# A change to a kernel

A Trainium2 kernel in raw Bass. Each change is traced through the code before it is run; then its result is given, and at the end why.

## The inputs

From the reference program:

~~~python
D_MODEL = 1024
BATCH = 1
SEQ = 512
DEPTH = 1
GRID_W = 64
N_HEADS = 16
HEAD_DIM = D_MODEL // N_HEADS
ATTN_WIDTH = N_HEADS * HEAD_DIM
WIN_ROWS = 8
WIN_COLS = 16
Q_COLS = 16
K_COLS = 32
N_CBLK = GRID_W // Q_COLS
LRU_WIDTH = D_MODEL
LRU_BLOCKS = 16
LRU_BLOCK = LRU_WIDTH // LRU_BLOCKS
LRU_C = 8.0
CONV_W = 4
CONV_LEFT = 2
D_FF = 2816
FFN_RES = 0.5
EPS = 1e-6
IN_WIDTH = 2 * LRU_WIDTH + 3 * ATTN_WIDTH + 2 * D_MODEL
DEPTH_2 = 2
HEAD_DIM_2 = 64
SC_WIDTH = 512
SC_TAPS = 3
DA_HEADS = 8
DA_WIDTH = DA_HEADS * HEAD_DIM_2
DA_PAIRS = ((128, 1), (512, 4), (2048, 16))
CC_WIDTH = 512
CC_TAPS = 31
SB_HEADS = 8
SB_WIDTH = SB_HEADS * HEAD_DIM_2
BLOCK_Q = 128
FFN_TAPS = 3
REL_BUCKETS = 32
REL_MAX_DIST = 2048
N_EVEN = (DEPTH_2 + 1) // 2
N_ODD = DEPTH_2 // 2
EVEN_IN = 3 * SC_WIDTH + 3 * DA_WIDTH
EVEN_MIX = SC_WIDTH + DA_WIDTH
ODD_IN = 2 * CC_WIDTH + 3 * SB_WIDTH
ODD_MIX = CC_WIDTH + SB_WIDTH
_drawn_inputs = setup_inputs
def setup_inputs(seed=0):
    out = dict(first_inputs(seed))
    for name, value in second_inputs(seed + 1).items():
        if name != "x":
            out[name + "_2"] = value
    return out
def setup_inputs(seed=0):
    import zlib
    import numpy as np
    out = dict(_drawn_inputs(seed))
    spreads = {}
    factors = {'norm_ffn1': 3.245,
     'norm_mix': 3.57,
     'q_norm': 8.0,
     'k_norm': 8.0,
     'rel_pos_bias': 14.614,
     'norm_ffn2': 13.157,
     'b_cc_2': 133.9,
     'ln_cc_b_2': 200.0,
     'b_ffn_conv_2': 123.933,
     'conv_b': 2.892,
     'norm_g_2': 18.804,
     'rel_bias_2': 63.088,
     'ln_cc_g_2': 64.0}
    for name, (base, spread) in spreads.items():
        noise = np.random.default_rng([zlib.crc32(name.encode()), seed]).standard_normal(out[name].shape)
        drawn = base * np.exp(spread * noise) if base else spread * noise
        out[name] = __import__('jax').numpy.asarray(drawn.astype(out[name].dtype))
    for name, factor in factors.items():
        out[name] = (out[name] * factor).astype(out[name].dtype)
    return out
~~~

## The kernel

This version passes the check below. Parts that the changes do not touch are left out, as marked.

~~~python
from collections import namedtuple
from contextlib import ExitStack
import numpy as np
import concourse.bass as bass
from concourse import mybir
P = 128
SEQ = 512
D = 1024
DT = D // P
FF = 2816
FT = FF // P
EPS = 1e-6
# ... lines 13 to 41 left out
def wait(eng, sem, value):
    if not (isinstance(value, int) and value <= 0):
        eng.wait_ge(sem, value)
def own_wait(eng, held):
    eng.sem_inc(held, 1)
class Stream:
# ... lines 48 to 50 left out
    def __init__(self, dram, bodies, per, K, early=False, extra=None, split=None, first=None, banks=None):
        self.dram, self.bodies, self.per, self.K, self.extra = dram, bodies, per, K, extra
# ... lines 53 to 56 left out
        self.bank = {4: (0, 1, 2, 3), 5: (0, 1, 2, 3, 0), 6: (0, 1, 2, 3, 0, 1), 7: (0, 1, 2, 3, 0, 1, 2)}[per] if banks is None else banks
# ... lines 58 to 61 left out
        Stream.units_before += bodies * per
        Stream.loads_before = [l + bodies * self.raw.count(s) for s, l in enumerate(self.l0)]
    def done(self, i, j):
        return self.n0 + self.per * i + (j + 1)
# ... lines 66 to 75 left out
    def before(self, kind, i, j):
        ring = self.raw if kind == "raw" else self.split
        if kind == "split" and self.extra is not None and isinstance(i, int) and i < 2:
# ... lines 79 to 82 left out
            return self.done(*earlier[-1]) if earlier else self.after_old(kind, slot)
# ... lines 84 to 90 left out
def gated_recurrence_mixer(k, st, t, site):
    bank, S, free, scratch = k.bank, k.S, k.free, k.scratch
    N = st.bodies
# ... lines 94 to 108 left out
    g2 = scratch("m1", "g2", [SEQ])
# ... lines 110 to 123 left out
    M = k.sems("m1_", "evac gab_free zeroed sqk g2 g2p gth gelu qk_stat qk_rs qk_rr qkn conv gates gate_act t2_sqrt lru ix "
# ... lines 125 to 158 left out
    def evac(act, u, j):
# ... lines 160 to 165 left out
        act.wait_ge(S.mm_done, st.done(u, j))
# ... lines 167 to 206 left out
    def act(act, after):
        def body(p, units, tail):
# ... lines 209 to 220 left out
            for n in range(2):
                wait(act, M.hsum, p)
                act.wait_ge(M.evac, PER * p + (2 + n))
                act.activation(sqk[:, n], qk[:, n], ACT.Square).then_inc(M.sqk, 1)
# ... lines 225 to 238 left out
            act.activation(g2[:], gr[:], ACT.Square).then_inc(M.g2, 1)
# ... lines 240 to 249 left out
            act.activation(g2[:], g2[:], ACT.Tanh, scale=GELU_C).then_inc(M.gth, 1)
# ... lines 251 to 306 left out
        both = prob[:, s % 2].rearrange("p (b n) -> p b n", b=2)
# ... lines 308 to 333 left out
    def dve_scaled(dve, j):
        dve.wait_ge(S.mm_done, st.done(0, j))
        dve.wait_ge(S.rstd_done, site.norm + 1)
        src, by = bank[FIRST_BANK[j]][:], k.rstd_mix[:]
# ... lines 338 to 463 left out
    def v_ready(pe):
        return lambda f: pe.wait_ge(S.v_ready, site.v0 + f + 1)
# ... lines 466 to 533 left out
    def pool(pool):
        def body(p):
# ... lines 536 to 545 left out
            pool.wait_ge(M.g2, p + 1)
            own_wait(pool, k.held_pool)
            pool.tensor_scalar(g2[:], g2[:], 0.044715, 1.0, ALU.mult, ALU.add).then_inc(M.g2p, 1)
            pool.wait_ge(M.g2p, 2 * p + 1)
            pool.tensor_tensor(g2[:], g2[:], gr[:], ALU.mult).then_inc(M.g2p, 1)
            pool.wait_ge(M.gth, p + 1)
            own_wait(pool, k.held_pool)
            pool.tensor_scalar(g2[:], g2[:], 1.0, None, ALU.add).then_inc(M.gelu, 1)
            pool.wait_ge(M.gelu, 2 * p + 1)
            wait(pool, M.hsum, p)
            pool.tensor_tensor(g2[:], g2[:], gr[:], ALU.mult).then_inc(M.gelu, 1)
# ... lines 557 to 568 left out
            pool.tensor_tensor(y1[:], y1[:], g2[:], ALU.mult).then_inc(M.y1, 1)
# ... lines 570 to 577 left out
STICK_UNITS = (("a", 0), ("g", 0), ("a", 1), ("g", 1), ("q", 0), ("k", 0), ("v", 0), ("a", 2), ("g", 2), ("q", 1), ("k", 1),
# ... lines 579 to 584 left out
def conv_attention_mixer(k, st, t, site):
    bank, S, scratch = k.bank, k.S, k.scratch
    N, PER = st.bodies, st.per
# ... lines 588 to 626 left out
    def evac(act, u, j):
# ... lines 628 to 631 left out
        act.wait_ge(S.mm_done, st.done(u, j))
# ... lines 633 to 747 left out
    def dve_scaled(dve, j):
        dve.wait_ge(S.mm_done, st.done(0, j))
        dve.wait_ge(S.rstd_done, site.norm + 1)
        dst, src, by = (qk[:, 0], qk[:, 1], vT[:], gb[:], gc[:], xa[:])[j], bank[FIRST_BANK[j]][:], k.rstd_mix[:]
# ... lines 752 to 868 left out
    def v_ready(pe):
        return lambda f: pe.wait_ge(S.v_ready, site.v0 + f + 1)
# ... lines 871 to 942 left out
def stick_mixer(k, st, t, site):
    bank, S, scratch, col = k.bank, k.S, k.scratch, k.col
# ... lines 945 to 963 left out
    before = scratch("m3", "before", [P])
# ... lines 965 to 976 left out
    def unit_done(role, p):
        n = at_unit[role, p]
        return st.done(n // 4, n % 4)
    def out_of(role, p):
        return unit_bank(at_unit[role, p])[:]
    def sp(sp):
# ... lines 983 to 986 left out
        with sp.Fori(1, st.bodies) as i:
            for j in range(4):
                k.load_unit(sp, st, i, j)
    def act(act, after):
# ... lines 991 to 998 left out
        def gp_high(p):
# ... lines 1000 to 1002 left out
            if p >= 2:
                act.wait_ge(S.mm_done, unit_done("c", p - 2))
                act.wait_ge(M.gp_lo, p - 1)
            act.activation(gpH[:, p % 2], gp[:, p % 2], ACT.Copy).then_inc(M.gp_hi, 1)
        def take_q(p):
            act.wait_ge(S.mm_done, unit_done("q", p))
            wait(act, M.scores, 8 * p)
            act.activation(qk[:, 0], out_of("q", p), ACT.Copy).then_inc(M.ev_q, 1)
        def take_v(p):
            act.wait_ge(S.mm_done, unit_done("v", p))
# ... lines 1013 to 1131 left out
        for n in range(4):
            act.wait_ge(M.ln_c, n + 1)
            wait(act, M.ln_var, n - 1)
            act.activation(ln_sq[:, n % 2], cv[:, n], ACT.Square).then_inc(M.ln_sq, 1)
# ... lines 1136 to 1154 left out
    def dve(dve, after):
# ... lines 1156 to 1160 left out
        def scaled(role, p, dst, done):
            dve.wait_ge(S.mm_done, unit_done(role, p))
            dve.wait_ge(S.rstd_done, site.norm + 1)
            dve.tensor_tensor(dst, out_of(role, p), k.rstd_mix[:], ALU.mult).then_inc(done, 1)
# ... lines 1165 to 1178 left out
        def gp_low(p):
            dve.wait_ge(M.gp_hi, p + 1)
            if p >= 2:
                dve.wait_ge(S.mm_done, unit_done("c", p - 2))
# ... lines 1183 to 1197 left out
        def with_pe_taps(p):
            dve.wait_ge(S.mm_done, unit_done("c", p))
# ... lines 1200 to 1338 left out
    def pe(pe, c, after):
        taken = {"g": M.ev_g, "a": M.ev_a, "q": M.ev_q, "k": M.ev_k, "v": M.ev_v, "c": M.ev_c}
        def unit(n):
# ... lines 1342 to 1353 left out
            pe.wait_ge(S.lo_done, st.done(n // 4, n % 4))
# ... lines 1355 to 1361 left out
            last.then_inc(S.mm_done, 1)
# ... lines 1363 to 1413 left out
        for n in range(4):
            last = pe.transpose(bank[3][:, P * n:P * n + P], k.rstd_mix[:, P * n:P * n + P], k.ident[:])
# ... lines 1416 to 1503 left out
def build(nc, t):
# ... lines 1505 to 1515 left out
    GU3 = Stream(t["w_up_2a"], FT // 2, 4, 8, extra=26, first=(2, 3, None, None))
    DN3 = Stream(t["w_down_2a"], 4, 4, 11)
    IN3 = Stream(t["w_in_odd_2"], len(STICK_UNITS) // 4, 4, 8, extra=8, split=(2, 3, 0, 1), first=(0, 1, None, None))
    OUT3 = Stream(t["w_out_odd_2"], 2, 4, 8, early=True, split=(2, 3, 0, 1))
    GU4 = Stream(t["w_up_2b"], FT // 2, 4, 8, extra=18, first=(2, 3, None, None))
    DN4 = Stream(t["w_down_2b"], 4, 4, 11, split=(0, 1, 2, 1))
    with ExitStack() as ctx:
# ... lines 1523 to 1531 left out
        xT = at("xT", [DT, SEQ], 0)
# ... lines 1533 to 1536 left out
        rstd_mix = at("rstd_mix", [SEQ], RAW + 5120)
# ... lines 1538 to 1543 left out
        ones = at("ones", [P], o + 256)
# ... lines 1545 to 1555 left out
        square = at("square", [2, SEQ], T0 + 2048)
# ... lines 1557 to 1559 left out
        rstd = at("rstd", [SEQ], T0 + 4608)
        ssq = at("ssq", [SEQ], T0 + 5120)
# ... lines 1562 to 1564 left out
        extras = {n: (at(f"extraH{n}", [2, 1024], H0 + n * SEQ, F32R), at(f"extraL{n}", [2, 1024], L0 + n * SEQ, F32R))
                  for n in (26, 8, 18)}
        regions = {}
        def free(which, tile):
            regions[which] = [[H0 + tile * SEQ, H0 + (tile + 14) * SEQ], [L0 + tile * SEQ, L0 + (tile + 14) * SEQ], [T0, TOP]]
        def scratch(which, name, shape, dt=F32):
            n = 1
            for s in shape:
                n *= s
            n = -(-n // 8) * 8
            for r in regions[which]:
                if r[0] + n <= r[1]:
                    r[0] += n
                    return at(f"{which}_{name}", shape, r[0] - n, dt)
            raise AssertionError((name, regions[which]))
        bank = [ctx.enter_context(nc.psum_tensor(f"bank{b}", [P, 512], F32)) for b in range(8)]
        def sems(prefix, names):
            return Names(**{n: ctx.enter_context(nc.semaphore(prefix + n)) for n in names.split()})
        S = sems("", "consts gains hi_done lo_done mm_done sq_done ssq_done sq2_done ssq2_done stat_done rs_done rstd_done"
                     " uh_done u_ready vf_done vh_done v_ready gate_ev silu_done conv_done prod_done ah_done"
                     " a_ready proj_ev x_upd post_t down_t small out_done acc_done lam_exp held_dve held_pool"
                     " part_done part_ev part_sq part_sum part_stat part_rs part_rstd part_g part_t part_x")
        x_loaded = [ctx.enter_context(nc.semaphore(f"x_loaded{n}")) for n in range(4)]
        raw_loaded = [ctx.enter_context(nc.semaphore(f"raw_loaded{s}")) for s in range(5)]
        block = ctx.enter_context(nc.Block())
        def col(name, n=0):
            return cols[:, COLS[name] + n:COLS[name] + n + 1]
        def colr(name, n):
            return cols[:, bass.ds(COLS[name] + n, 1)] if not isinstance(n, int) else col(name, n)
        def colat(buf, first, n):
            return buf[:, first + n:first + n + 1] if isinstance(n, int) else buf[:, bass.ds(first + n, 1)]
        def tile_of(buf, n):
            return buf[:, n] if isinstance(n, int) else buf[:, bass.ds(n, 1)].rearrange("p a n -> p (a n)")
# ... lines 1598 to 1615 stand in the diff
        def split_at(st, i, j):
            slot = st.slot(i, j)
            if slot is None:
                return tuple(x[:, j - 2] for x in extras[st.extra])
            return tuple(w[:, slot * st.K * P:(slot + 1) * st.K * P] for w in (wH, wL))
        def load_unit(sp, st, i, j):
            wait(sp, S.lo_done, st.before("raw", i, j))
            src = st.dram[st.per * i + j] if isinstance(i, int) else \
                st.dram[bass.ds(st.per * i + j, 1)].rearrange("u p n -> p (u n)")
            sp.dma_start(raw_at(st, j), src).then_inc(raw_loaded[st.raw[j]], 16)
        def split_hi(act, st, i, j):
            wait(act, S.mm_done, st.before("split", i, j))
            act.wait_ge(raw_loaded[st.raw[j]], st.loaded(i, j))
            act.activation(split_at(st, i, j)[0], raw_at(st, j), ACT.Copy).then_inc(S.hi_done, 1)
        def split_lo(dve, st, i, j):
            dve.wait_ge(S.hi_done, st.done(i, j))
            w_h, w_l = split_at(st, i, j)
            dve.tensor_tensor(w_l, raw_at(st, j), w_h.bitcast(F32), ALU.subtract).then_inc(S.lo_done, 1)
        def products(pe, st, i, j, out, rhs, k0, ks, start, stop):
            xh, xl = rhs
            for k in ks:
                w_h, w_l = (w[:, k * P:(k + 1) * P] for w in split_at(st, i, j))
                pe.matmul(out, w_h, xh[:, k0 + k], start=start and k == ks[0], stop=False)
                pe.matmul(out, w_h, xl[:, k0 + k], start=False, stop=False)
                last = pe.matmul(out, w_l, xh[:, k0 + k], start=False, stop=stop and k == ks[-1])
            return last
        def unit_product(pe, st, i, j, out, rhs, k0, start, stop, ready=None):
            pe.wait_ge(S.lo_done, st.done(i, j))
            if ready is None:
                products(pe, st, i, j, out, rhs, k0, range(st.K), start, stop).then_inc(S.mm_done, 1)
                return
            for k in range(st.K):
                ready(k)
                last = products(pe, st, i, j, out, rhs, k0, (k,), start and k == 0, stop and k == st.K - 1)
            last.then_inc(S.mm_done, 1)
# ... lines 1651 to 1666 stand in the diff
            st = site.st
            for k in range(st.K):
                pe.wait_ge(S.u_ready, site.u0 + k + 1)
                last = []
                for j, out in enumerate(outs):
                    if k == 0:
                        pe.wait_ge(S.lo_done, st.done(0, j))
                    last.append(products(pe, st, 0, j, out, (H, L), site.u, (k,), k == 0, k == st.K - 1))
                if k == site.stat_after:
                    column_sum(pe, c, site.stat_bank, site.post is not None)
# ... lines 1677 to 1690 stand in the diff
            act.activation(rs[:], bank[on][:], ACT.Ln, bias=eps_col[:]).then_inc(S.rs_done, 1)
            act.wait_ge(S.rs_done, c.norms + 1)
            act.activation(dst[:], rs[:], ACT.Exp, scale=-0.5).then_inc(S.rstd_done, 1)
            c.norms += 1
        def scaled_hi(act, site, n):
            act.activation(tile_of(H, site.u + n), tile_of(xT, n), ACT.Copy, scale=site.gain(n)).then_inc(S.uh_done, 1)
        def scaled_lo(dve, site, n):
            dve.wait_ge(S.uh_done, site.u0 + 1 + n)
            dve.scalar_tensor_tensor(tile_of(L, site.u + n), tile_of(xT, n), site.gain(n),
                                     tile_of(H, site.u + n).bitcast(F32), ALU.mult, ALU.subtract).then_inc(S.u_ready, 1)
        def enter_act(act, c, site):
            st = site.st
            for j in (2, 3):
                split_hi(act, st, 0, j)
            if site.post is None:
# ... lines 1706 to 1719 stand in the diff
            for j in (2, 3):
                split_lo(dve, st, 0, j)
            if site.post is None:
                return
            b = 8 * c.posts
            def add_square2(n):
                dve.wait_ge(S.sq2_done, b + n + 1)
                if n > 1:
                    dve.wait_ge(S.ssq2_done, 7 * c.posts + n - 1)
                dve.tensor_tensor(ssq[:], square[:, 0] if n == 1 else ssq[:], square[:, n % 2], ALU.add)\
                   .then_inc(S.ssq2_done, 1)
            dve.wait_ge(S.rstd_done, site.norm)
            for n in range(DT + 1):
                if n < DT:
                    wait(dve, S.x_upd, b + n - 1)
                    dve.scalar_tensor_tensor(hf[:, n % 2], mixT[:, site.mix + n], site.post(n), rstd[:], ALU.mult,
                                             ALU.mult).then_inc(S.post_t, 1)
                    dve.wait_ge(S.post_t, b + n + 1)
# ... lines 1738 to 1748 stand in the diff
                act.activation(H[:, site.v + n], hf[:, n % 2], ACT.Copy).then_inc(S.vh_done, 1)
        def normal_dve(dve, site, lo, hi):
            def low(n):
                dve.wait_ge(S.vh_done, site.v0 + n + 1)
                dve.tensor_tensor(L[:, site.v + n], hf[:, n % 2], H[:, site.v + n].bitcast(F32), ALU.subtract)\
                   .then_inc(S.v_ready, 1)
            dve.wait_ge(S.rstd_done, site.norm + 1)
            for n in range(lo, hi):
                wait(dve, S.v_ready, site.v0 + n - 1 if n >= 2 else 0)
                dve.scalar_tensor_tensor(hf[:, n % 2], xT[:, n], site.gain(n), site.rstd[:], ALU.mult,
                                         ALU.mult).then_inc(S.vf_done, 1)
                if n > lo:
                    low(n - 1)
            low(hi - 1)
        def ffn_bank(i, j):
            return bank[4 + j] if isinstance(i, int) and i == 0 else bank[j]
        def ffn_pe(pe, c, site):
            st, f0 = site.st, FT * c.ffns
            first_products(pe, c, site, [ffn_bank(0, j)[:] for j in range(site.lead)])
            for j in range(site.lead, 4):
                unit_product(pe, st, 0, j, ffn_bank(0, j)[:], (H, L), site.u, True, True)
                if j == 1:
                    column_sum(pe, c, site.stat_bank, False)
            for j in range(4):
# ... lines 1773 to 1778 stand in the diff
                    unit_product(pe, st, i, j, ffn_bank(i, j)[:], (H, L), site.u, True, True)
            c.ffns += 1
        def ffn_act(act, c, site, ab, conv, after):
            st, f0, v0 = site.st, FT * c.ffns, FT * c.convs
            def gate(i, b):
                act.wait_ge(S.gate_ev, f0 + 2 * i + b + 1)
                if not isinstance(i, int) or i > 0:
                    act.wait_ge(S.prod_done, f0 + 2 * i + b - 1)
                if conv is None:
                    act.activation(silu_g[:, b], gate_s[:, b], ACT.Silu).then_inc(S.silu_done, 1)
                else:
                    w, bb = conv
                    act.activation(silu_g[:, b], gate_s[:, b], ACT.Identity, scale=colr(w, 2 * FT + 2 * i + b),
                                   bias=colr(bb, 2 * i + b)).then_inc(S.acc_done, 1)
                    act.wait_ge(S.conv_done, 2 * (v0 + 2 * i + b + 1) if isinstance(i, int)
                                else 2 * (v0 + b + 1) + 4 * i)
                    act.activation(silu_g[:, b], silu_g[:, b], ACT.Silu).then_inc(S.silu_done, 1)
            def up(i, b):
                act.wait_ge(S.prod_done, f0 + 2 * i + b + 1)
                act.activation(tile_of(H, ab + 2 * i + b), prod[:, b], ACT.Copy).then_inc(S.ah_done, 1)
            gate(0, 0)
            up(0, 0)
            def body(i, ip):
                split_hi(act, st, i, 0)
                gate(ip, 1)
                split_hi(act, st, i, 1)
                up(ip, 1)
                split_hi(act, st, i, 2)
                gate(i, 0)
                split_hi(act, st, i, 3)
                up(i, 0)
            if site.lead == 4:
# ... lines 1811 to 1818 left out
            with act.Fori(2, st.bodies) as i:
                body(i, i - 1)
            split_hi(act, after, 0, 0)
            gate(st.bodies - 1, 1)
            split_hi(act, after, 0, 1)
            up(st.bodies - 1, 1)
            c.ffns += 1
            c.convs += conv is not None
        def ffn_dve(dve, c, site, ab, conv, after):
            st, f0, v0 = site.st, FT * c.ffns, FT * c.convs
            def gate(i, b):
                if isinstance(i, int) and i == 0:
                    dve.wait_ge(S.rstd_done, site.norm + 1)
                else:
                    if conv is None:
                        dve.wait_ge(S.silu_done, f0 + 2 * i + b - 1)
                    else:
                        dve.wait_ge(S.acc_done, v0 + 2 * i + b - 1)
                dve.wait_ge(S.mm_done, st.done(i, 2 * b))
                dve.tensor_tensor(gate_s[:, b], ffn_bank(i, 2 * b)[:], rstd[:], ALU.mult).then_inc(S.gate_ev, 1)
            def taps(i, b):
                if conv is None:
                    return
                w, _ = conv
                acc0 = v0 + b + 1
# ... lines 1844 to 1850 left out
            def product(i, b):
                dve.wait_ge(S.silu_done, f0 + 2 * i + b + 1)
                dve.wait_ge(S.mm_done, st.done(i, 2 * b + 1))
# ... lines 1854 to 1889 left out
            with dve.Fori(2, st.bodies) as i:
                body(i, i - 1)
            i = st.bodies - 1
# ... lines 1893 to 1895 left out
            taps(i, 1)
            split_lo(dve, after, 0, 1)
            product(i, 1)
            low(i, 1)
            c.ffns += 1
            c.convs += conv is not None
        def proj_start(pe, st, j, ab, ks):
            pe.wait_ge(S.lo_done, st.done(0, j))
            products(pe, st, 0, j, bank[j][:], (H, L), ab, ks, True, False)
        def proj_pe(pe, c, st, ab, ready, late, nxt):
            upm = 2 if st.K == 11 else 1
            p0 = 8 * c.projs
            def body(i, first):
                for j in range(4):
                    m, part = j // upm, j % upm
                    per = 4 // upm
                    if part == 0 and not first:
                        pe.wait_ge(S.proj_ev, p0 + per * i + (m + 1 - per))
                    if first and late is not None:
                        for k in late:
                            if j == 0:
                                ready(k)
                            last = products(pe, st, 0, j, bank[m][:], (H, L), ab, (k,), False, k == late[-1])
                        last.then_inc(S.mm_done, 1)
                    else:
                        unit_product(pe, st, i, j, bank[m][:], (H, L), ab + part * st.K, part == 0, part == upm - 1,
                                     (lambda k: ready(part * st.K + k)) if first and m == 0 else None)
            if late is None:
                pe.wait_ge(S.prod_done, FT * c.ffns - 1)
            body(0, True)
            with pe.Fori(1, st.bodies - (1 if nxt.st is None else 0)) as i:
                body(i, False)
# ... lines 1928 to 1935 stand in the diff
            return (lastH[:], lastL[:]) if j == 3 else split_at(st, i, j)
        def parts_pe(pe, c, st, ab):
            i = st.bodies - 1
            def stat(h):
                pe.wait_ge(S.part_sum, 2 * h + 2)
                pe.matmul(bank[4][:, HALVES[h]], ones[:], ssq[:, HALVES[h]], start=True, stop=True)\
                  .then_inc(S.part_stat, 1)
            for h, cols_h in enumerate(HALVES):
                for m in range(2):
                    if h == 0:
                        pe.wait_ge(S.proj_ev, 8 * c.projs + 2 * i + m - 1)
                    out = bank[2 * h + m][:, cols_h]
                    for j in (2 * m, 2 * m + 1):
                        if h == 0:
                            pe.wait_ge(S.lo_done, st.done(i, j))
                        w_h, w_l = last_split(st, i, j)
                        for k in range(st.K):
                            f = (j % 2) * st.K + k
                            wk = slice(k * P, (k + 1) * P)
                            pe.matmul(out, w_h[:, wk], H[:, ab + f, cols_h], start=f == 0, stop=False)
                            pe.matmul(out, w_h[:, wk], L[:, ab + f, cols_h], start=False, stop=False)
                            last = pe.matmul(out, w_l[:, wk], H[:, ab + f, cols_h], start=False, stop=f == FT - 1)
                    last.then_inc(S.part_done, 1)
                    if h == 1 and m == 0:
                        stat(0)
            stat(1)
        def parts_act(act, c, st, nxt):
            i, q = st.bodies - 1, c.projs + 1
            at_mix = lambda n: mixT[:, nxt.mix + n]
            def scaled(n, cols_t):
                act.activation(at_mix(n)[:, cols_t], at_mix(n)[:, cols_t], ACT.Copy, scale=nxt.post(n))\
                   .then_inc(S.part_g, 1)
            for j in range(4):
                if j == 3:
                    act.wait_ge(S.mm_done, st.n0)
                    act.wait_ge(raw_loaded[st.raw[j]], st.loaded(i, j))
                    act.activation(lastH[:], raw_at(st, j), ACT.Copy).then_inc(S.hi_done, 1)
                else:
                    split_hi(act, st, i, j)
                if j == 1:
                    act.wait_ge(S.proj_ev, 8 * c.projs + 2 * i)
                    square_tile(act, q, DT - 3, at_mix(DT - 3), 1)
            act.wait_ge(S.sq_done, 8 * q + DT - 2)
            for n in range(DT - 2):
                scaled(n, slice(0, SEQ))
# ... lines 1981 to 1987 stand in the diff
                    act.wait_ge(S.part_sq, 2 * h + m + 1)
                    scaled(DT - 2 + m, cols_h)
                act.wait_ge(S.part_stat, h + 1)
                act.activation(rs[:, cols_h], bank[4][:, cols_h], ACT.Ln, bias=eps_col[:]).then_inc(S.part_rs, 1)
                act.wait_ge(S.part_rs, h + 1)
                act.activation(rstd[:, cols_h], rs[:, cols_h], ACT.Exp, scale=-0.5).then_inc(S.part_rstd, 1)
        def parts_dve(dve, c, st, nxt):
            i, q = st.bodies - 1, c.projs + 1
            for j in range(4):
                if j == 3:
                    dve.wait_ge(S.hi_done, st.done(i, j))
                    dve.tensor_tensor(lastL[:], raw_at(st, j), lastH[:].bitcast(F32), ALU.subtract).then_inc(S.lo_done, 1)
                else:
                    split_lo(dve, st, i, j)
                if j == 1:
                    dve.wait_ge(S.mm_done, st.done(i - 1, 3))
                    dve.tensor_tensor(mixT[:, nxt.mix + DT - 3], bank[1][:], rstd[:], ALU.mult).then_inc(S.proj_ev, 1)
                    add_square(dve, q, DT - 4, 0)
            add_square(dve, q, DT - 3, 1)
            for h, cols_h in enumerate(HALVES):
                for m in range(2):
                    dve.wait_ge(S.part_done, 2 * h + m + 1)
                    dve.tensor_tensor(mixT[:, nxt.mix + DT - 2 + m, cols_h], bank[2 * h + m][:, cols_h], rstd[:, cols_h],
# ... lines 2011 to 2017 stand in the diff
                dve.wait_ge(S.part_g, DT - 2 + 2 * h + 2)
                dve.wait_ge(S.part_rstd, h + 1)
                by = rstd[:, cols_h]
                by = bass.AP(tensor=by.tensor, offset=by.offset, ap=[by.ap[0], [0, 2], by.ap[-1]])
                for n in range(DT // 2):
                    both = slice(2 * n, 2 * n + 2)
                    mixed = mixT[:, nxt.mix + 2 * n:nxt.mix + 2 * n + 2, cols_h]
                    dve.tensor_tensor(mixed, mixed, by, ALU.mult).then_inc(S.part_t, 1)
                    dve.wait_ge(S.part_t, 4 * h + n + 1)
                    dve.tensor_tensor(xT[:, both, cols_h], xT[:, both, cols_h], mixed, ALU.add).then_inc(S.part_x, 1)
        def proj_act(act, c, st, nxt, meanwhile):
            upm = 2 if st.K == 11 else 1
            per = 4 // upm
            q, p0 = c.projs + 1, 8 * c.projs
            act.preload_act_table_set(NORM_TABLES)
            def squares(i, j):
                if j % upm == upm - 1:
                    m = j // upm
# ... lines 2036 to 2042 stand in the diff
                        square_tile(act, q, n, tile_of(mixT, nxt.mix + n), m % 2)
            for j in range(4):
                if j >= st.early:
                    split_hi(act, st, 0, j)
                if j >= 2:
                    squares(0, j - 2)
            def body(i, before):
                for j in range(4):
                    split_hi(act, st, i, j)
                    squares(before if j < 2 else i, (j - 2) % 4)
            body(1, 0)
            if meanwhile is not None:
                meanwhile()
            if st.bodies > 2:
                with act.Fori(2, st.bodies - (nxt.st is None)) as i:
                    body(i, i - 1)
            if nxt.st is None:
                parts_act(act, c, st, nxt)
                return
            split_hi(act, nxt.st, 0, 0)
            squares(st.bodies - 1, 2)
            split_hi(act, nxt.st, 0, 1)
            if nxt.post is None or st.K == 11:
                squares(st.bodies - 1, 3)
            else:
                act.wait_ge(S.mm_done, st.done(st.bodies - 1, 3))
                square_tile(act, q, DT - 1, bank[per - 1][:], 1)
            c.projs += 1
        def proj_dve(dve, c, st, scale, nxt, meanwhile):
            upm = 2 if st.K == 11 else 1
            per = 4 // upm
            q = c.projs + 1
            ffn_rstd = st.K == 11
            def take(i, j):
# ... lines 2077 to 2080 left out
                dve.wait_ge(S.mm_done, st.done(i, j))
                src = bank[m][:]
                if nxt.post is not None and ffn_rstd:
                    dve.tensor_tensor(tile_of(mixT, nxt.mix + n), src, rstd[:], ALU.mult).then_inc(S.proj_ev, 1)
                elif nxt.post is not None:
                    dve.tensor_copy(tile_of(mixT, nxt.mix + n), src).then_inc(S.proj_ev, 1)
                else:
                    x_m = tile_of(xT, n)
                    if ffn_rstd:
                        dve.tensor_tensor(hf[:, m], src, rstd[:], ALU.mult).then_inc(S.down_t, 1)
                        dve.wait_ge(S.down_t, DT * c.downs + n + 1)
                        src = hf[:, m]
                    dve.scalar_tensor_tensor(x_m, src, scale, x_m, ALU.mult, ALU.add).then_inc(S.proj_ev, 1)
                if not (isinstance(i, int) and i == 0 and m == 0):
                    if nxt.post is None:
                        scaled_lo(dve, nxt, n - 1)
                    add_square(dve, q, n - 1, (m + 1) % 2)
            for j in range(4):
                if j >= st.early:
                    split_lo(dve, st, 0, j)
                if j >= 2:
                    take(0, j - 2)
            def body(i, before):
                for j in range(4):
                    split_lo(dve, st, i, j)
                    take(before if j < 2 else i, (j - 2) % 4)
            body(1, 0)
            if meanwhile is not None:
                meanwhile()
            if st.bodies > 2:
                with dve.Fori(2, st.bodies - (1 if nxt.st is None else 0)) as i:
                    body(i, i - 1)
            if nxt.st is None:
                parts_dve(dve, c, st, nxt)
                return
            split_lo(dve, nxt.st, 0, 0)
            take(st.bodies - 1, 2)
            split_lo(dve, nxt.st, 0, 1)
            if nxt.post is None:
                take(st.bodies - 1, 3)
                scaled_lo(dve, nxt, DT - 1)
                add_square(dve, q, DT - 1, 1)
            elif ffn_rstd:
# ... lines 2124 to 2133 stand in the diff
        k = Names(bank=bank, S=S, free=free, scratch=scratch, sems=sems, load_unit=load_unit, split_hi=split_hi,
                  split_lo=split_lo, split_at=split_at, unit_product=unit_product, first_products=first_products, proj_start=proj_start,
                  normal_act=normal_act, normal_dve=normal_dve, H=H, L=L, HL=(H, L), rstd_mix=rstd_mix, tile_of=tile_of,
                  colat=colat, colr=colr, col=col, hbg=hbg, sp2=sp2, nsp4=nsp4, qg=qg, eps_col=eps_col, ident=ident,
                  heads1=heads1, ones_half=ones_half, held_dve=S.held_dve, held_pool=S.held_pool)
        mixers = (gated_recurrence_mixer(k, IN1, t, in1), conv_attention_mixer(k, IN2, t, in2), stick_mixer(k, IN3, t, in3))
        phases = [
            ("ffn", gu1, 8, None), ("proj", DN1, 8, 0.5, in1, None), ("mix", in1, 0, OUT1), ("proj", OUT1, 0, 1.0, gu2, 0),
            ("ffn", gu2, 0, None), ("proj", DN2, 0, 0.5, in2, None), ("mix", in2, 1, OUT2), ("proj", OUT2, 22, None, gu3, 1),
            ("ffn", gu3, 8, 0), ("proj", DN3, 8, None, in3, None), ("mix", in3, 2, OUT3), ("proj", OUT3, 8, None, gu4, 2),
            ("ffn", gu4, 0, 1), ("proj", DN4, 0, None, end, None),
        ]
        def conv_cols(layer):
            return None if layer is None else (f"w_ffn_conv_2@{layer}", f"b_ffn_conv_2@{layer}")
        for layer in range(2):
            COLS[f"w_ffn_conv_2@{layer}"] = COLS["w_ffn_conv_2"] + 66 * layer
            COLS[f"b_ffn_conv_2@{layer}"] = COLS["b_ffn_conv_2"] + 22 * layer
        @block.sync
        def _(sp):
            sp.dma_start(cols[:, 0:DT], t["cols"][:, 0:DT]).then_inc(S.gains, 16)
            for n in range(4):
                sp.dma_start(xT[:, 2 * n:2 * n + 2], t["xT"][:, 2 * n:2 * n + 2]).then_inc(x_loaded[n], 16)
                if n == 0:
                    load_unit(sp, GU1, 0, 0)
            for j in range(1, 4):
                load_unit(sp, GU1, 0, j)
            sp.dma_start(cols[:, DT:N_COLS], t["cols"][:, DT:N_COLS]).then_inc(S.consts, 16)
            sp.dma_start(ident[:], t["ident"]).then_inc(S.consts, 16)
            sp.dma_start(heads1[:], t["heads1"]).then_inc(S.consts, 16)
            for n, (kind, *rest) in enumerate(phases):
                if kind == "mix":
                    mixers[rest[1]].sp(sp)
                else:
# ... lines 2167 to 2169 left out
                    with sp.Fori(1, st.bodies) as i:
                        for j in range(4):
                            load_unit(sp, st, i, j)
            for n in range(DT):
                both, cols_h = slice(2 * (n % 4), 2 * (n % 4) + 2), HALVES[n // 4]
                sp.wait_ge(S.part_x, n + 1)
                sp.dma_start(t["out"][:, both, cols_h], xT[:, both, cols_h]).then_inc(S.out_done, 16)
            sp.wait_ge(S.out_done, 16 * DT)
        @block.scalar
        def _(act):
# ... lines 2180 to 2193 left out
            for n in range(DT):
                square_tile(act, 0, n, xT[:, n], n % 2)
# ... lines 2196 to 2206 left out
        def _(dve):
# ... lines 2208 to 2228 left out
                for n in range(15, 1, -2):
                    then(dve.scalar_tensor_tensor(acc_, acc_, 1.0 / n, s2, ALU.add, ALU.mult))
                then(dve.scalar_tensor_tensor(acc_, acc_, 1.0, s_, ALU.add, ALU.mult))
                then(dve.tensor_scalar(acc_, acc_, 4.0, None, ALU.mult))
                then(dve.tensor_scalar(neg, neg, 0.0, 2.0, ALU.max, ALU.mult))
                then(dve.tensor_tensor(out_, neg, acc_, ALU.add))
                then(dve.tensor_scalar(k.nsp4[:], sp2[:], -2.0, None, ALU.mult))
                assert steps[0] == SMALL
            then(dve.memset(ones[:], 1.0 / D))
            then(dve.memset(ones_half[:], 1.0 / HALF_W))
            then(dve.memset(eps_col[:], EPS))
            assert steps[0] == MEMSETS
            dve.wait_ge(S.gains, 16)
            for n in range(DT):
                dve.wait_ge(x_loaded[n // 2], 16)
                scaled_lo(dve, gu1, n)
                if n == 1:
                    split_lo(dve, GU1, 0, 0)
            split_lo(dve, GU1, 0, 1)
            for n in range(DT):
                add_square(dve, 0, n, n % 2)
            enter_dve(dve, c, gu1)
            for n, (kind, *rest) in enumerate(phases):
                if kind == "ffn":
                    ffn_dve(dve, c, rest[0], rest[1], conv_cols(rest[2]), phases[n + 1][1])
                elif kind == "proj":
                    proj_dve(dve, c, rest[0], rest[2], rest[3], small_constants if n == 1 else None)
                    if rest[3].st is not None:
                        enter_dve(dve, c, rest[3])
                else:
                    mixers[rest[1]].dve(dve, rest[2])
        @block.tensor
# ... lines 2261 to 2267 stand in the diff
                elif kind == "proj":
                    if rest[4] is None:
                        proj_pe(pe, c, rest[0], rest[1], lambda f: pe.wait_ge(S.a_ready, FT * (c.ffns - 1) + f + 1), None,
                                rest[3])
                    else:
                        mixer = mixers[rest[4]]
                        proj_pe(pe, c, rest[0], rest[1], mixer.y_ready(pe), mixer.late, rest[3])
                else:
                    mixers[rest[1]].pe(pe, c, rest[2])
        @block.gpsimd
        def _(pool):
            c = Tally()
            for kind, *rest in phases:
                if kind == "mix":
                    mixers[rest[1]].pool(pool)
INPUTS = ("xT", "cols", "ident", "heads1", "win_mask", "gate_w", "rpb", "rel_bias_2", "dist_onehot", "dist_add", "before",
          "w_ffn1_gu", "w_ffn1_down", "w_in", "w_out", "w_ffn2_gu", "w_ffn2_down", "w_in_even_2", "w_out_even_2", "w_up_2a",
          "w_down_2a", "w_in_odd_2", "w_out_odd_2", "w_up_2b", "w_down_2b")
def shape_constants():
    heads1 = np.zeros((P, P), np.float32)
    heads1[:64, :64] = heads1[64:, 64:] = 1.0 / 64
    win = np.full((P, 3, 256), NEG, np.float32)
    for n in (0, 1, 3):
        for c in range(16):
            qc = 16 * n + c
            first = min(max(qc - 8, 0), GRID_W - 16)
            for kc in range(first, first + 16):
                at = (kc - KSTART[n]) * ROWS
                win[c * ROWS:(c + 1) * ROWS, MASK_OF[n], at:at + ROWS] = 0.0
    onehot = np.zeros((32, DIST), np.float32)
    add = np.full((8, DIST), NEG, np.float32)
    for y in range(DIST):
# ... lines 2300 to 2307 left out
    before = np.where(np.arange(P)[None, :] < np.arange(P)[:, None], 0.0, NEG).astype(np.float32)
# ... lines 2309 to 2312 left out
def laid_out(x):
# ... lines 2314 to 2332 left out
    out["xT"] = np.ascontiguousarray(x["x"][0].T.reshape(DT, P, SEQ).swapaxes(0, 1))
# ... lines 2334 to 2375 left out
~~~

## The check

Each version is built for the chip and then run in the instruction-level simulator with its race detector on. The run must end, and the outputs must be finite and agree with the reference within bounds. A version can fail by a data race, a semaphore race, a deadlock, NaN or inf, wrong values, a read of memory that it has not written, or a refusal by the build. The simulator fills memory that was never written with NaN and refuses most reads of bytes that still belong to an earlier tile.

## Change 1, to the kernel above

~~~diff
--- before.py
+++ after.py
@@ -1598,18 +1598,18 @@
         def gain(name, first):
             return lambda n: colr(name, first + n)
         def site(st, u, norm, u0, by, lead, stat_bank, stat_after, rstd, post=None, mix=None, v=None, v0=None, y=None,
-                 scratch=None):
+                 scratch=None, squares_last=False):
             return Names(st=st, u=u, norm=norm, u0=u0, gain=by, lead=lead, stat_bank=stat_bank, stat_after=stat_after,
-                         rstd=rstd, post=post, mix=mix, v=v, v0=v0, y=y, scratch=scratch)
+                         rstd=rstd, post=post, mix=mix, v=v, v0=v0, y=y, scratch=scratch, squares_last=squares_last)
         g2 = "norm_g_2"
         gu1 = site(GU1, 0, 0, 0, gain("norm_ffn1", 0), 1, 3, None, rstd)
         in1 = site(IN1, 0, 1, 8, gain("norm_mix", 0), 2, 4, 2, rstd_mix, v=8, v0=0, y=0, scratch=16)
         gu2 = site(GU2, 22, 2, 16, gain("norm_ffn2", 0), 2, 3, 2, rstd)
         in2 = site(IN2, 22, 3, 24, gain(g2, 0), 2, 4, 2, rstd_mix, v=0, v0=8, y=22, scratch=8)
-        gu3 = site(GU3, 0, 5, 32, gain(g2, 16), 4, 3, 6, rstd, post=gain(g2, 8), mix=0)
-        in3 = site(IN3, 0, 7, 40, gain(g2, 32), 4, 2, 6, rstd_mix, post=gain(g2, 24), mix=0, y=8,
-                   scratch=16)
-        gu4 = site(GU4, 22, 9, 48, gain(g2, 48), 4, 3, 6, rstd, post=gain(g2, 40), mix=22)
+        gu3 = site(GU3, 0, 5, 32, gain(g2, 16), 4, 3, None, rstd, post=gain(g2, 8), mix=0, squares_last=True)
+        in3 = site(IN3, 0, 7, 40, gain(g2, 32), 4, 2, 7, rstd_mix, post=gain(g2, 24), mix=0, y=8,
+                   scratch=16, squares_last=True)
+        gu4 = site(GU4, 22, 9, 48, gain(g2, 48), 4, 3, None, rstd, post=gain(g2, 40), mix=22, squares_last=True)
         end = site(None, None, 10, None, None, None, None, None, rstd, post=gain(g2, 56), mix=22)
         def raw_at(st, j):
             return raw[:, st.raw[j] * st.K * P:(st.raw[j] + 1) * st.K * P]
@@ -1651,16 +1651,22 @@
         class Tally:
             def __init__(self):
                 self.norms = self.sums = self.sums2 = self.posts = self.ffns = self.convs = self.projs = self.downs = 0
-        def keep_busy(pe, times, on):
-            for _ in range(times):
-                pe.matmul(bank[on][:, 0:P], ones[:], ones[:], start=True, stop=True)
+        def adds(q):
+            return 8 * q - max(0, min(q, 7) - 4)
+        def post_sum(pe, c, on):
+            pe.wait_ge(S.ssq_done, adds(c.sums) + 7)
+            pe.matmul(bank[on][:], ones[:], ssq[:], start=True, stop=False)
+            c.sums += 1
+            pe.wait_ge(S.sq_done, 8 * c.sums)
+            pe.matmul(bank[on][:], ones[:], square[:, 1], start=False, stop=True).then_inc(S.stat_done, 1)
+            c.norms += 1
         def column_sum(pe, c, on, pool_sum):
             if pool_sum:
                 c.sums2 += 1
                 pe.wait_ge(S.ssq2_done, 7 * c.sums2)
             else:
                 c.sums += 1
-                pe.wait_ge(S.ssq_done, 8 * c.sums)
+                pe.wait_ge(S.ssq_done, adds(c.sums))
             pe.matmul(bank[on][:], ones[:], ssq[:], start=True, stop=True).then_inc(S.stat_done, 1)
             c.norms += 1
         def first_products(pe, c, site, outs):
@@ -1677,14 +1683,14 @@
             for l in last:
                 l.then_inc(S.mm_done, 1)
         def square_tile(act, q, m, src, odd):
-            wait(act, S.ssq_done, 8 * q + m - 1)
+            wait(act, S.ssq_done, adds(q) + m - 1)
             act.activation(square[:, odd], src, ACT.Square).then_inc(S.sq_done, 1)
         def add_square(dve, q, m, odd):
             dve.wait_ge(S.sq_done, 8 * q + 1 + m)
             if isinstance(m, int) and m == 0:
                 dve.tensor_copy(ssq[:], square[:, odd]).then_inc(S.ssq_done, 1)
             else:
-                dve.wait_ge(S.ssq_done, 8 * q + m)
+                dve.wait_ge(S.ssq_done, adds(q) + m)
                 dve.tensor_tensor(ssq[:], ssq[:], square[:, odd], ALU.add).then_inc(S.ssq_done, 1)
         def root(act, c, on, dst):
             act.wait_ge(S.stat_done, c.norms + 1)
@@ -1706,14 +1712,19 @@
                 root(act, c, site.stat_bank, site.rstd)
                 return
             root(act, c, 4, rstd)
+            def square2(n):
+                wait(act, S.ssq2_done, 7 * c.posts + max(1, n - 2) if n >= 2 else 0)
+                act.activation(square[:, n % 2], xT[:, n], ACT.Square).then_inc(S.sq2_done, 1)
             for n in range(DT):
                 act.wait_ge(S.x_upd, 8 * c.posts + n + 1)
                 scaled_hi(act, site, n)
-                wait(act, S.ssq2_done, 7 * c.posts + max(1, n - 2) if n >= 2 else 0)
-                act.activation(square[:, n % 2], xT[:, n], ACT.Square).then_inc(S.sq2_done, 1)
-            c.posts += 1
+                if not site.squares_last:
+                    square2(n)
             for i, j in ((1, 0), (1, 1)):
                 split_hi(act, st, i, j)
+            for n in range(DT if site.squares_last else 0):
+                square2(n)
+            c.posts += 1
             root(act, c, site.stat_bank, site.rstd)
         def enter_dve(dve, c, site):
             st = site.st
@@ -1738,11 +1749,13 @@
                     dve.tensor_tensor(xT[:, n], xT[:, n], hf[:, n % 2], ALU.add).then_inc(S.x_upd, 1)
                 if n >= 1:
                     scaled_lo(dve, site, n - 1)
-                if n >= 2:
+                if n >= 2 and not site.squares_last:
                     add_square2(n - 1)
-            c.posts += 1
             for i, j in ((1, 0), (1, 1)):
                 split_lo(dve, st, i, j)
+            for n in range(1, DT if site.squares_last else 1):
+                add_square2(n)
+            c.posts += 1
         def normal_act(act, site, lo, hi):
             for n in range(lo, hi):
                 act.wait_ge(S.vf_done, site.v0 + n + 1)
@@ -1773,6 +1786,8 @@
                 if j == site.stat_bank:
                     pe.wait_ge(S.rs_done, site.norm + 1)
                 unit_product(pe, st, 1, j, ffn_bank(1, j)[:], (H, L), site.u, True, True)
+                if j == 0 and site.squares_last:
+                    column_sum(pe, c, site.stat_bank, True)
             with pe.Fori(2, st.bodies) as i:
                 for j in range(4):
                     pe.wait_ge(S.prod_done if j % 2 else S.gate_ev, f0 + 2 * i + (j // 2 - 1))
@@ -1928,8 +1943,7 @@
             if nxt.st is None:
                 parts_pe(pe, c, st, ab)
             elif nxt.post is not None:
-                column_sum(pe, c, 4, False)
-                keep_busy(pe, 18, 7)
+                post_sum(pe, c, 4)
             c.projs += 1
         HALVES = (slice(0, HALF_T), slice(HALF_T, SEQ))
         def last_split(st, i, j):
@@ -1981,7 +1995,7 @@
             for h, cols_h in enumerate(HALVES):
                 for m in range(2):
                     act.wait_ge(S.part_ev, 2 * h + m + 1)
-                    act.wait_ge(S.ssq_done, 8 * q + DT - 3 + m)
+                    act.wait_ge(S.ssq_done, adds(q) + DT - 3 + m)
                     act.activation(square[:, m, cols_h], at_mix(DT - 2 + m)[:, cols_h], ACT.Square)\
                        .then_inc(S.part_sq, 1)
                 for m in range(2):
@@ -2011,7 +2025,7 @@
                                       ALU.mult).then_inc(S.part_ev, 1)
                 for m in range(2):
                     dve.wait_ge(S.part_sq, 2 * h + m + 1)
-                    dve.wait_ge(S.ssq_done, 8 * q + DT - 2)
+                    dve.wait_ge(S.ssq_done, adds(q) + DT - 2)
                     wait(dve, S.part_sum, 2 * h + m)
                     dve.tensor_tensor(ssq[:, cols_h], ssq[:, cols_h], square[:, m, cols_h], ALU.add)\
                        .then_inc(S.part_sum, 1)
@@ -2036,7 +2050,7 @@
                     n = per * i + m
                     act.wait_ge(S.proj_ev, p0 + 1 + n)
                     if nxt.post is None:
-                        wait(act, S.ssq_done, 8 * q + n - 1)
+                        wait(act, S.ssq_done, adds(q) + n - 1)
                         scaled_hi(act, nxt, n)
                         act.activation(square[:, m % 2], tile_of(xT, n), ACT.Square).then_inc(S.sq_done, 1)
                     else:
@@ -2124,10 +2138,9 @@
                 add_square(dve, q, DT - 2, 0)
                 dve.wait_ge(S.mm_done, st.done(st.bodies - 1, 3))
                 dve.tensor_tensor(mixT[:, nxt.mix + DT - 1], bank[per - 1][:], rstd[:], ALU.mult).then_inc(S.proj_ev, 1)
-                add_square(dve, q, DT - 1, 1)
             else:
                 add_square(dve, q, DT - 2, 0)
-                add_square(dve, q, DT - 1, 1)
+                dve.wait_ge(S.mm_done, st.done(st.bodies - 1, 3))
                 dve.tensor_copy(mixT[:, nxt.mix + DT - 1], bank[per - 1][:]).then_inc(S.proj_ev, 1)
             c.downs += ffn_rstd and nxt.post is None
             c.projs += 1
@@ -2261,7 +2274,6 @@
         def _(pe):
             c = Tally()
             pe.wait_ge(S.small, MEMSETS)
-            keep_busy(pe, 24, 0)
             for kind, *rest in phases:
                 if kind == "ffn":
                     ffn_pe(pe, c, rest[0])
~~~

### Trace

1. The hunks in order.
- `site` gains `squares_last`. gu3 and gu4 get `stat_after=None`, in3 gets 7, and all three set the flag.
- `keep_busy` goes. `adds(q)` and `post_sum` arrive (bank 4, `ssq`, `square[:, 1]`), and `column_sum` waits on `adds`.
- `square_tile` and `add_square` use `adds(q)`.
- `enter_act` and `enter_dve` move the second squares and their adds behind the splits of (1,0) and (1,1), and `c.posts += 1` moves to the end.
- `ffn_pe` puts the column sum after unit (1,0).
- `proj_pe` calls `post_sum`. The parts code and `squares` use `adds`.
- `proj_dve` drops the last `add_square` in both post branches, and the K=8 branch waits on `mm_done` before copying from its bank.
- The first `keep_busy(pe, 24, 0)` goes.

2. Does `adds` match the real count? Norm groups are q=0 at the start, then DN1=1, OUT1=2, DN2=3, OUT2=4, DN3=5, OUT3=6, DN4=7. Groups 4, 5 and 6 now add seven tiles. `adds` gives 32, 39, 46, 53 for q=4..7. Real totals: 4·8=32, then +7 each: 39, 46, 53. Equal.

3. PE tally. gu1, in1, gu2 and in2 use the non-post sum, with waits `adds(1..4)` = 8, 16, 24, 32. `post_sum` at sums=4 waits 32+7=39, then sums=5 and `sq_done` 40. The next waits are 46 and 48, then 53 and 56. Group 4 ends its squares at 8·4+8=40. The counts agree, and each call raises `stat_done` and `c.norms` once.

4. Does DN4's parts code hold? `square_tile(act, q, DT-3, ...)` at q=7 waits 53+4. The late tiles wait for 53+5 and 53+6. The whole-tile adds 0..5 reach 59 = 53+6, so `adds(q) + DT - 2` is met. No hang here.

5. `post_sum` data. The first matmul reads `ssq` once tiles 0..6 are added. The second reads `square[:, 1]`, tile 7's slot: K=8 passes 1, and K=11 has m=1. Tile 7's square waits `adds(q)+6`, so tile 5 in the same slot has been added. Flags are start=True then start=False over the same 512 columns of bank 4; the first sets the written bits and the second adds. The sum covers eight tiles.

6. Who overwrites those operands next? ACT's `root(act, c, 4, rstd)` waits `stat_done`, raised by the second matmul. The Trainium skill's TensorE page says matmuls complete in program order, so the first has ended too. ACT's `square2(0)` comes after that root. DVE's first new write of `ssq` waits `sq2_done`, hence is after it also. DVE's last read of `square[:, 0]` precedes `ssq_done` 39, which the PE waited on.

7. Rewriting `rstd`. In the K=11 branch DVE reads `rstd` for mixT tile 7 and raises `proj_ev`. ACT squares that tile only after `proj_ev`, and root follows through `sq_done` and `stat_done`. Closed. In K=8 the copy does not read `rstd`.

8. Second squares, by hand, with posts=0. n=0 and 1 go free; n=2 and 3 wait 1; n=4 waits 2; n=7 waits 5. Add 1 reads both slots, add 2 slot 0, add 5 slot 1. So n=4 overwrites slot 0 after add 2, and n=7 overwrites slot 1 after add 5. DVE adds 1..7 give seven increments, matching `7 * c.sums2`. `c.posts` now rises after both loops, so bases are unchanged. ACT has already waited for every `x_upd`, so xT is final.

9. Can the later squares form a cycle? ACT: scaled_hi 0..7, split_hi (1,0), (1,1), squares, root. DVE: updates and scaled_lo, split_lo (1,0), (1,1), adds. Neither split needs a second square. PE for gu3: first products, unit (1,0) on `lo_done`, then `column_sum` on `ssq2_done` 7, then (1,1), (1,2), and for j=3 `rs_done` 6. Unit (1,2) needs a split after root, and root needs only the sum already issued. No cycle. The full `before("split", ...)` is left out, but GU3's first slots 2 and 3 differ from those body 1 starts with, and a wait on body 0's `mm_done` would be met before the sum as well.

10. in3 at k=7. `last` holds the k=7 matmuls, issued before `column_sum`, and `then_inc(S.mm_done, 1)` goes onto them, so `mm_done` may rise before the sum ends. Does a consumer then overwrite `ssq` or `square`? ACT's mixer code comes after root; DVE's `scaled` waits `rstd_done` 8. Other early writes of the stick mixer are left out; no printed one precedes that wait.

11. Stat banks. For gu3 the sum goes to bank 3 after unit (1,0) in bank 0; the copy out of bank 3 by DVE precedes its seventh add, which the sum waits on. ACT's read of bank 3 is before the first root. Unit (1,3) waits `rs_done`. For in3, bank 2 stays the stat bank, as DN3 uses banks 0 and 1.

12. The K=8 tail, OUT2 and OUT3. ACT waits `mm_done` and does `square_tile(act, q, DT - 1, bank[per - 1][:], 1)`. DVE now waits only for the same `mm_done` and copies from bank 3. Formerly `add_square(dve, q, DT - 1, 1)` waited for ACT's square first. So ACT and DVE may read the same bank and quadrants together. The Trainium skill's PSUM page counts this as a collision on silicon, reads against reads included. It is a real hazard. Neither access writes bank 3; whether the check's detector flags two reads is not shown by the printed lines.

13. mixT tile 7 after that copy: DVE reads it at n=7 of the enter loop, behind the later waits on `x_upd` and `post_t`. The copy keeps its place there. The removed `keep_busy` wrote banks 7 and 0 only, with no increments; the `S.small` wait stays and still covers `ones`. Operands of the new matmuls are fp32 SBUF into PSUM, 512 columns, one bank: legal.

14. Weighing. Counts, tallies, slot reuse and order all close. The one exposed place is the unordered ACT and DVE read of bank 3 at the end of OUT2 and OUT3, which would be B if the detector counts two reads as a bank conflict. As a memory race it lacks a write. The riskiest new access, the PE read of `square[:, 1]`, is closed by `pe.wait_ge(S.sq_done, 8 * c.sums)` and by root's wait on `stat_done`. The forecast is a pass, with B the main alternative.

Verdict before the run: it passes the check (chance of passing: 66 in 100).

### Result

The version failed with a data race.

~~~text
PsumBankConflict: PSUM bank conflict (core 0): Activation READ(bank3) and the earlier DVE READ(bank3) both use PSUM bank 3, partitions 0-31, and nothing orders them: the earlier instruction is DVE instruction #1094 and engine Activation is only synchronized with DVE instructions through #1091.
Prior Instruction I-5378 : DVE TensorCopy wait:S[mm_done]>=216 out=[dt.float32@mixT_52_set+3584:[[15360, 128], [1, 512]]] in=[dt.float32@bank3_set:[[512, 128], [1, 512]]]  update:S[proj_ev]++1
Current Instruction I-2486 : ACT Activation wait:S[ssq_done]>=38 out=[dt.float32@square_71_set+512:[[1024, 128], [1, 512]]] in=[dt.float32@bank3_set:[[512, 128], [1, 512]], 0, 1, 0] func=ActivationFunctionType.Square  update:S[sq_done]++1
~~~

## Trying a fix

Step 12 found this. The ACT `Square` (`ssq_done` >= 38 = `adds(4)` + 6, OUT2) and DVE `TensorCopy` (`mm_done` >= 216) both read bank 3, unordered. Waiting for `sq_done` at 8q + 8 before copying restores the order without the dropped add.

~~~diff
--- before.py
+++ after.py
@@ -2141,5 +2141,5 @@
             else:
                 add_square(dve, q, DT - 2, 0)
-                dve.wait_ge(S.mm_done, st.done(st.bodies - 1, 3))
+                dve.wait_ge(S.sq_done, 8 * q + DT)
                 dve.tensor_copy(mixT[:, nxt.mix + DT - 1], bank[per - 1][:]).then_inc(S.proj_ev, 1)
             c.downs += ffn_rstd and nxt.post is None
~~~

The copy starts after ACT's eighth square, which itself waited for `mm_done`, so both the bank read and the product are ordered. ACT needs only six adds of the group, issued by DVE before this wait, so no cycle arises. Both K=8 tails use the line, with targets 40 and 56. The K=11 tail squares from `mixT`. What remains is a second fault in the moved squares or in left-out mixer lines, hidden until now. Chance of passing: 88 in 100.

The patched version passed the check.

The run confirms that waiting for ACT's square closes the reported pair and that no second fault shows in the check; the patched version was not run on a chip. It cures the fault. It gives up only the overlap of the two bank reads, which is not allowed, and keeps the rest of change 1. OUT3 takes the same patched line at 56, and no run tested either place alone.

## Why change 1 failed

The deciding rule is in the message and in the Trainium skill's PSUM page: two engines may not use one bank and quadrant at once, reads against reads included. Before the change, the `sq_done` wait inside `add_square(dve, q, DT - 1, 1)` stood ahead of the copy and held it back. On a chip (not run) an overlap raises `PSUM_COLLISION` and can return wrong data; nothing prevents the overlap here.

The trace in hindsight. Step 12 reached the real pair, pointed to the removed `add_square` wait and cited the page that counts two reads as a collision. It then left open whether "the check's detector flags two reads". Step 14 weighed that down with "As a memory race it lacks a write" and forecast a pass. That was the error: a PSUM bank conflict needs no write, and the check reports it as a data race.

The printed code was enough to see that the pair has no order. Both sides wait for the same `mm_done`, ACT's other wait is only `adds(q) + 6`, and no increment from one read reaches a wait ahead of the other. Step 14 is also false where it says "Counts, tallies, slot reuse and order all close", since this pair has no order and closed counts do not give it one.

Steps 2, 5 and 8 hold: the totals, the `post_sum` operands and the slot reuse of the second squares. The patched version leaves them as they were and passed.

To carry over. When an add or other consumer is removed from an engine's queue, list what its semaphore wait also ordered behind it. If a later instruction there uses a PSUM bank and quadrant that another engine uses too, an order between the two is required, even when both only read.
